# A change to a kernel

A Trainium2 kernel in Tile. Each change is traced through the code before it is run; then its result is given, and at the end why.

## The inputs

From the reference program:

~~~python
D_MODEL = 1024
BATCH = 1
SEQ = 256
DEPTH = 1
CHUNK = 64
GMLP_BLOCK = 128
GMLP_GROUPS = 4
GMLP_WIDTH = D_MODEL
GMLP_GROUP_DIM = GMLP_WIDTH // GMLP_GROUPS
SB_HEADS = 16
SB_HEAD_DIM = 64
SB_WIDTH = SB_HEADS * SB_HEAD_DIM
SB_QBLOCK = 128
D_FF = 2816
N_BRANCHES = 2
D_IN = 2 * GMLP_WIDTH + 3 * SB_WIDTH + N_BRANCHES * D_MODEL
EPS = 1e-6
DEPTH_2 = 2
N_HEADS = 16
HEAD_DIM = D_MODEL // N_HEADS
D_FF_2 = 4 * D_MODEL
N_A_LAYERS = DEPTH_2 // 2
N_B_LAYERS = DEPTH_2 - N_A_LAYERS
MOBA_BLOCK = 256
MOBA_TOPK = 3
MOBA_Q_CHUNK = 16
FOX_Q_BLOCK = 128
RMS_EPS = 1e-6
NEG_INF = -1e30
_drawn_inputs = setup_inputs
def setup_inputs(seed=0):
    out = dict(first_inputs(seed))
    for name, value in second_inputs(seed + 1).items():
        if name != "x":
            out[name + "_2"] = value
    return out
def setup_inputs(seed=0):
    import zlib
    import numpy as np
    out = dict(_drawn_inputs(seed))
    spreads = {}
    factors = {'b_gate': 5.164,
     'gmlp_ln_g': 4.17,
     'gmlp_ln_b': 3.738,
     'ff2_norm': 2.975,
     'attn_norm_2': 8.0,
     'kv_norm_2': 8.0,
     'mlp_norm_2': 3.553,
     'final_norm_2': 2.854}
    for name, (base, spread) in spreads.items():
        noise = np.random.default_rng([zlib.crc32(name.encode()), seed]).standard_normal(out[name].shape)
        drawn = base * np.exp(spread * noise) if base else spread * noise
        out[name] = __import__('jax').numpy.asarray(drawn.astype(out[name].dtype))
    for name, factor in factors.items():
        out[name] = (out[name] * factor).astype(out[name].dtype)
    return out
~~~

## The kernel

This version passes the check below.

~~~python
from contextlib import ExitStack
import concourse.bass as bass
import concourse.tile as tile
from concourse import mybir
from concourse._compat import with_exitstack
F32 = mybir.dt.float32
F32R = mybir.dt.float32r
BF = mybir.dt.bfloat16
I32 = mybir.dt.int32
AF = mybir.ActivationFunctionType
OP = mybir.AluOpType
AX = mybir.AxisListType
D = 1024
T = 256
DFF = 2816
DFF2 = 4096
EPS = 1e-6
NEG = -1e30
RAW = 6
HI = 5
LO = 4
class Group:
    def __init__(self, ring, srcs, ktiles, xin, tok=False, stagger=False):
        self.ring, self.srcs, self.ktiles, self.xin = ring, srcs, ktiles, xin
        self.tok, self.stagger = tok, stagger
        self.width = sum(c for _, _, c in srcs)
        self.banks = self.width // 256
        self.kph = 1024 // self.width
        self.ps = None
@with_exitstack
def decoder_kernel(
    ctx: ExitStack,
    tc: tile.TileContext,
    x, ff1_norm, ff1_w_gate, ff1_w_up, ff1_w_down, mix_norm, w_in, b_gate, gmlp_ln_g, gmlp_ln_b,
    gmlp_w_s, gmlp_b_s, w_branch_a, w_branch_b, w_out, ff2_norm, ff2_w_gate, ff2_w_up,
    ff2_w_down, final_norm, attn_norm_2, moba_w_qkv_2, fox_w_q_2, w_o_2, kv_norm_2, w_kv_2,
    w_f_2, b_f_2, mlp_norm_2, w_up_2, w_down_2, final_norm_2,
    out,
):
    nc = tc.nc
    V, S, PE = nc.vector, nc.scalar, nc.tensor
    consts = ctx.enter_context(tc.tile_pool(name="consts", bufs=1))
    raws = ctx.enter_context(tc.tile_pool(name="raws", bufs=RAW))
    whis = ctx.enter_context(tc.tile_pool(name="whis", bufs=HI))
    wlos = ctx.enter_context(tc.tile_pool(name="wlos", bufs=LO))
    big = ctx.enter_context(tc.tile_pool(name="big", bufs=1))
    tmps = ctx.enter_context(tc.tile_pool(name="tmps", bufs=9))
    smalls = ctx.enter_context(tc.tile_pool(name="smalls", bufs=4))
    psum = ctx.enter_context(tc.tile_pool(name="psum", bufs=4, space=bass.MemoryType.PSUM))
    ctx.enter_context(tc.manual_schedule())
    def slot(i, shape, dt=F32, name="slot"):
        return big.tile(shape, dt, name=f"{name}{i}", tag=f"s{i}")
    def temp(dt=F32, name="tmp"):
        return tmps.tile([128, 768], dt, name=name, tag="tmp")
    def bank(ring):
        return psum.tile([128, 512], F32, name=f"ps{ring}", tag=f"ps{ring}")
    def raw32(ap):
        return ap.bitcast(F32)
    def v2(ap):
        return ap.rearrange("p (a b) -> p a b", a=2)
    def bc2(ap):
        return ap[:, None, :].to_broadcast([128, 2, T])
    halves, units, events, before = [], [], {}, {}
    def at(u, fn, *a):
        events.setdefault(int(u), []).append((fn, a))
    def pre(u, fn, *a):
        before.setdefault(int(u), []).append((fn, a))
    def add(g):
        g.u0 = len(units)
        hs = []
        for k0 in range(0, g.ktiles, g.kph):
            hs.append(len(halves))
            halves.append((g, k0))
        n = len(hs) - (2 if g.stagger else 0)
        units.extend((g, [h]) for h in hs[:n])
        if g.stagger:
            units.append((g, hs[n:]))
        g.u1 = len(units) - 1
        return g
    raw_t, hi_t, lo_t = {}, {}, {}
    state = {"hi": 0, "lo": 0, "dma": 0}
    def issue_dma():
        h = state["dma"]
        if h >= len(halves):
            return
        state["dma"] += 1
        g, k0 = halves[h]
        t = raws.tile([128, g.kph, g.width], F32, name="raw", tag="raw")
        raw_t[h] = t
        off = 0
        for ap, c0, cols in g.srcs:
            ld = ap.shape[1]
            nc.sync.dma_start(
                t[:, :, off:off + cols],
                bass.AP(tensor=ap.tensor, offset=ap.offset + k0 * 128 * ld + c0,
                        ap=[[ld, 128], [128 * ld, g.kph], [1, cols]]))
            off += cols
    def split_hi(n):
        while state["hi"] <= min(n, len(halves) - 1):
            h = state["hi"]
            state["hi"] += 1
            hi_t[h] = whis.tile([128, 1024], F32R, name="whi", tag="whi")
            S.activation(hi_t[h], raw_t[h].rearrange("p k c -> p (k c)"), AF.Copy)
    def split_lo(n):
        while state["lo"] <= min(n, len(halves) - 1):
            h = state["lo"]
            state["lo"] += 1
            lo_t[h] = wlos.tile([128, 1024], F32R, name="wlo", tag="wlo")
            V.tensor_sub(lo_t[h], raw_t.pop(h).rearrange("p k c -> p (k c)"), raw32(hi_t[h]))
            issue_dma()
    def unit_mm(u):
        g, hs = units[u]
        if g.ps is None:
            g.ps = [bank(g.ring) for _ in range(g.banks)]
            g.started = [False] * g.banks
        seq = [(h, kl) for h in hs for kl in range(g.kph)]
        def mm(b, dst, lhsT, rhs, stop):
            PE.matmul(dst, lhsT, rhs, start=not g.started[b], stop=stop, skip_group_check=True)
            g.started[b] = True
        def ws(h, kl, b):
            k = halves[h][1] + kl
            last = k == g.ktiles - 1
            for j in range(2):
                nt = 2 * b + j
                col = kl * g.width + nt * 128
                wh, wl = hi_t[h][:, col:col + 128], lo_t[h][:, col:col + 128]
                xh, xl = g.xin(k, nt)
                dst = g.ps[b][:, j * T:(j + 1) * T]
                mm(b, dst, wh, xh, False)
                mm(b, dst, wh, xl, False)
                mm(b, dst, wl, xh, last and j == 1)
        def tsm(h, kl, tok):
            k = halves[h][1] + kl
            last = k == g.ktiles - 1
            nch = g.width // 512
            xh, xl = g.xin(k, 0)
            xh, xl = xh[:, tok * 128:(tok + 1) * 128], xl[:, tok * 128:(tok + 1) * 128]
            for ch in range(nch):
                col = kl * g.width + ch * 512
                b = tok * nch + ch
                mm(b, g.ps[b], xh, hi_t[h][:, col:col + 512], False)
                mm(b, g.ps[b], xh, lo_t[h][:, col:col + 512], False)
            for ch in range(nch):
                col = kl * g.width + ch * 512
                b = tok * nch + ch
                mm(b, g.ps[b], xl, hi_t[h][:, col:col + 512], last)
        fn, n = (tsm, 2) if g.tok else (ws, g.banks)
        if len(hs) > 1:
            for b in range(n):
                for h, kl in seq:
                    fn(h, kl, b)
        else:
            for h, kl in seq:
                for b in range(n):
                    fn(h, kl, b)
    jp = consts.tile([128, 128], I32)
    nc.gpsimd.iota(jp, pattern=[[1, 128]], base=0, channel_multiplier=-1)
    ident = consts.tile([128, 128], F32)
    V.tensor_scalar(ident, jp, 0.0, None, op0=OP.is_equal)
    x_in = slot(0, [128, 2, D], name="xin")
    gains = consts.tile([128, 128], F32)
    V.memset(gains, 0.0)
    gains0 = tmps.tile([128, 768], F32, name="gains0", tag="tmp")
    V.memset(gains0[:, :128], 0.0)
    def rows(ap, r, n, dst=gains):
        S.dma_start(dst[r:r + n, :128], bass.AP(tensor=ap.tensor, offset=ap.offset, ap=[[128, n], [1, 128]]))
    for t in range(2):
        for hf in range(2):
            nc.sync.dma_start(
                x_in[:, t, hf * 512:(hf + 1) * 512],
                bass.AP(tensor=x.tensor, offset=x.offset + t * 128 * D + hf * 512, ap=[[D, 128], [1, 512]]))
    rows(ff1_norm, 0, 8, gains0)
    G_FF1, G_MIX, G_FF2, G_FIN, G_AT, G_KV, G_MLP, G_BG = 0, 8, 16, 24, 32, 48, 56, 72
    rows(mix_norm, G_MIX, 8)
    rows(ff2_norm, G_FF2, 8)
    rows(final_norm, G_FIN, 8)
    rows(attn_norm_2, G_AT, 16)
    rows(kv_norm_2, G_KV, 8)
    rows(mlp_norm_2, G_MLP, 16)
    rows(b_gate, G_BG, 16)
    bs_bc = consts.tile([128, 4, 128], F32)
    w_s = consts.tile([128, 4, 128], F32)
    wf_raw = consts.tile([128, 8, 16], F32)
    bf_col = consts.tile([16, 1], F32)
    S.dma_start(w_s, bass.AP(tensor=gmlp_w_s.tensor, offset=gmlp_w_s.offset,
                             ap=[[128, 128], [128 * 128, 4], [1, 128]]))
    S.dma_start(bs_bc, bass.AP(tensor=gmlp_b_s.tensor, offset=gmlp_b_s.offset,
                               ap=[[0, 128], [128, 4], [1, 128]]))
    S.dma_start(wf_raw, bass.AP(tensor=w_f_2.tensor, offset=w_f_2.offset,
                                ap=[[16, 128], [128 * 16, 8], [1, 16]]))
    S.dma_start(bf_col, bass.AP(tensor=b_f_2.tensor, offset=b_f_2.offset, ap=[[1, 16], [1, 1]]))
    gcol = consts.tile([128, 128], F32)
    gfa = consts.tile([128, 8], F32)
    ones = consts.tile([128, 128], F32)
    V.memset(ones, 1.0)
    eps = consts.tile([128, 1], F32)
    V.memset(eps, EPS)
    one = ones[:, 0:1]
    zero = consts.tile([128, 1], F32)
    V.memset(zero, 0.0)
    xT = consts.tile([128, 8, T], F32)
    identb = consts.tile([128, 128], BF)
    maskS = consts.tile([128, 2, 128], BF)
    tri = consts.tile([128, 128], F32R)
    nones = consts.tile([128, 128], F32R)
    dist = consts.tile([128, 384], F32)
    maskA = consts.tile([128, 384], F32)
    wmT = consts.tile([128, 4, 128], F32)
    def late_consts():
        V.tensor_copy(identb, ident)
        for j in range(2):
            V.tensor_scalar(maskS[:, j, :], jp, 0.0, NEG, op0=OP.is_le, op1=OP.mult)
        V.tensor_scalar(tri, jp, 0.0, -1.0, op0=OP.is_le, op1=OP.mult)
        V.tensor_scalar(nones, ones, -1.0, None, op0=OP.mult)
        V.tensor_scalar(dist[:, 256:384], jp, -1.0, None, op0=OP.mult)
        V.tensor_copy(dist[:, 128:256], dist[:, 256:384])
        V.tensor_scalar(dist[:, 0:128], dist[:, 256:384], 128.0, None, op0=OP.add)
        V.memset(maskA[:, 0:128], 0.0)
        V.tensor_scalar(maskA[:, 128:256], jp, 0.0, NEG, op0=OP.is_gt, op1=OP.mult)
        V.tensor_scalar(maskA[:, 256:384], jp, 0.0, NEG, op0=OP.is_gt, op1=OP.mult)
    def w_s_prep(ring):
        p = bank(ring)
        for g in range(4):
            PE.transpose(p[:, g * 128:(g + 1) * 128], w_s[:, g, :], ident)
        V.tensor_copy(wmT, p.rearrange("p (g t) -> p g t", g=4))
        V.memset(wmT[64:128, :, 0:64], 0.0)
    def hn_tiles():
        return (big.tile([128, 8, T], F32R, name="hnh", tag="hnh"),
                big.tile([128, 8, T], F32R, name="hnl", tag="hnl"))
    def scaled(dst, src, cols, k):
        hh, hl = dst
        S.activation(hh[:, k, :], src, AF.Copy, scale=cols[:, k:k + 1])
        V.scalar_tensor_tensor(hl[:, k, :], src, cols[:, k:k + 1], raw32(hh[:, k, :]),
                               op0=OP.mult, op1=OP.subtract)
    def split(hi, lo, src):
        S.activation(hi, src, AF.Copy)
        V.tensor_sub(lo, src, raw32(hi))
    def resid(g, alpha, outs, banks):
        for b in banks:
            xb = xT[:, 2 * b:2 * b + 2, :]
            V.scalar_tensor_tensor(xb, v2(g.ps[b]), alpha, xb, op0=OP.mult, op1=OP.add)
            for k in (2 * b, 2 * b + 1):
                for (hh, _), cols in outs:
                    S.activation(hh[:, k, :], xT[:, k, :], AF.Copy, scale=cols[:, k:k + 1])
        for b in banks:
            for k in (2 * b, 2 * b + 1):
                for (hh, hl), cols in outs:
                    V.scalar_tensor_tensor(hl[:, k, :], xT[:, k, :], cols[:, k:k + 1], raw32(hh[:, k, :]),
                                           op0=OP.mult, op1=OP.subtract)
    R = {}
    def squares(cols=None):
        sq = []
        for b in range(4):
            t = temp(name="sq")
            if cols is None:
                S.activation(v2(t[:, :512]), xT[:, 2 * b:2 * b + 2, :], AF.Square)
            else:
                for j in range(2):
                    k = 2 * b + j
                    S.activation(t[:, j * T:(j + 1) * T], xT[:, k, :], AF.Square, scale=cols[:, k:k + 1])
            sq.append(t[:, :512])
        return sq
    def add_up(acc, sq):
        V.tensor_add(sq[0], sq[0], sq[1])
        V.tensor_add(sq[2], sq[2], sq[3])
        V.tensor_add(sq[0], sq[0], sq[2])
        V.tensor_add(acc, sq[0][:, :T], sq[0][:, T:])
    def norm_at(u, ring, two=False, cols=False):
        n = 512 if two else T
        def a():
            R["sq"] = squares()
            R["acc"] = smalls.tile([128, 2, T], F32, name="acc", tag="acc", bufs=1)
        def b():
            add_up(R["acc"][:, 0, :], R["sq"])
            if two:
                R["sq"] = squares(gcol[:, G_FIN:G_FIN + 8])
        def b2():
            add_up(R["acc"][:, 1, :], R["sq"])
        def c():
            p = bank(ring)
            R["p"] = p
            PE.matmul(p[:, :n], ones, R["acc"].rearrange("p a t -> p (a t)")[:, :n], start=True, stop=True)
            r = smalls.tile([128, T], F32, name="rstd", tag="rstd", bufs=2)
            S.activation(r, p[:, :T], AF.Sqrt, bias=eps, scale=1.0 / D)
            R["r"] = r
        def d():
            r = R["r"]
            V.reciprocal(r, r)
            if two:
                r2 = smalls.tile([128, T], F32, name="rstd2", tag="rstd", bufs=2)
                V.tensor_mul(r2, r, r)
                V.tensor_mul(r2, r2, R["p"][:, T:])
                S.activation(r2, r2, AF.Sqrt, bias=eps, scale=1.0 / D)
                R["r2"] = r2
            else:
                e(r)
        def d2():
            r, r2 = R["r"], R["r2"]
            V.reciprocal(r2, r2)
            V.tensor_mul(r2, r2, r)
            e(r2)
        def d3(ks):
            for k in ks:
                V.scalar_tensor_tensor(xT[:, k, :], xT[:, k, :], gcol[:, G_FIN + k:G_FIN + k + 1], R["r"],
                                       op0=OP.mult, op1=OP.mult)
        def e(r):
            R["bc"] = r
            if cols:
                rq = smalls.tile([128, T], F32, name="rq", tag="rq", bufs=1)
                V.tensor_scalar(rq, r, 0.125, None, op0=OP.mult)
                R["q"] = rq
        def f():
            r = R["bc"]
            p = bank(ring)
            for t in range(2):
                PE.transpose(p[:, t * 128:(t + 1) * 128], r[:, t * 128:(t + 1) * 128], ident)
            rc = smalls.tile([128, 2], F32, name="rcol", tag="rcol", bufs=2)
            V.tensor_copy(rc, p[:, :T].rearrange("p (t c) -> p t c", t=2)[:, :, 0])
            R["col"] = rc
        at(u + 1, a)
        at(u + 2, b)
        if two:
            at(u + 3, b2)
        v = u + 4 if two else u + 3
        at(v, c)
        at(v + 1, d)
        if two:
            at(v + 2, d2)
            for i in range(4):
                at(v + 3 + i, d3, (2 * i, 2 * i + 1))
            v += 1
        if cols:
            at(v + 2, f)
    def colsof(base, i=0):
        return gcol[:, base + 8 * i:base + 8 * i + 8]
    A, B = "A", "B"
    cur = {}
    def hn_in(k, nt):
        return cur["hn"][0][:, k, :], cur["hn"][1][:, k, :]
    def fixed_in(name):
        def f(k, nt):
            h, l = cur[name]
            assert (id(h), k) in ready, (name, k)
            return h[k // 8][:, k % 8, :], l[k // 8][:, k % 8, :]
        return f
    ready = set()
    def hidden(name, his, los):
        def mk():
            cur[name] = ([slot(i, [128, 8, T], F32R, name=name + "h") for i in his],
                         [slot(i, [128, 8, T], F32R, name=name + "l") for i in los])
        return mk
    def hid(name, nt):
        h, l = cur[name]
        return h[nt // 8][:, nt % 8:nt % 8 + 2, :], l[nt // 8][:, nt % 8:nt % 8 + 2, :]
    def put_hidden(u, name, nt, src, fin=None):
        hv, lv = hid(name, nt)
        def lo():
            V.tensor_sub(lv, src, raw32(hv))
            ready.update((id(cur[name][0]), nt + j) for j in range(2))
        S.activation(hv, src, AF.Copy)
        pre(u + 1, lo)
    def swiglu_evac(u, g, n0, bg, bu, name):
        r = bc2(R["bc"])
        t, w = temp(name="gt"), temp(name="ut")
        tv, uv = v2(t[:, :512]), v2(w[:, :512])
        V.tensor_mul(tv, v2(g.ps[bg]), r)
        V.tensor_mul(uv, v2(g.ps[bu]), r)
        S.activation(tv, tv, AF.Silu)
        def b():
            V.tensor_mul(uv, uv, tv)
            put_hidden(u + 1, name, n0, uv)
        pre(u + 1, b)
    def ffn(ring, name, wg, wu, wd, his, los):
        other = {A: B, B: A}
        r, first = ring, None
        for i in range(6):
            c0 = 512 * i
            w = min(512, DFF - c0)
            g = add(Group(r, [(wg, c0, w), (wu, c0, w)], 8, hn_in))
            if first is None:
                first = g
                at(g.u0, hidden(name, his, los))
                norm_at(g.u0, other[r])
            nb = g.banks // 2
            for b in range(nb):
                at(g.u1 + b, swiglu_evac, g.u1 + b, g, 4 * i + 2 * b, b, nb + b, name)
            r = other[r]
        return add(Group(r, [(wd, 0, D)], DFF // 128, fixed_in(name), stagger=True))
    g1, u1, d1 = ff1_w_gate[0], ff1_w_up[0], ff1_w_down[0]
    ff1 = ffn(A, "ffa", g1, u1, d1, (1, 2, 3), (4, 5, 6))
    def resid_to(g, alpha, bases):
        def f():
            outs = []
            cur["hn"] = hn_tiles()
            outs.append((cur["hn"], bases[0]()))
            if len(bases) > 1:
                cur["hn2"] = (slot(6, [128, 8, T], F32R, name="kvh"), slot(7, [128, 8, T], F32R, name="kvl"))
                outs.append((cur["hn2"], bases[1]()))
            resid(g, alpha, outs, (0, 1))
            at(g.u1 + 1, resid, g, alpha, outs, (2, 3))
        at(g.u1, f)
    resid_to(ff1, 0.5, [lambda: colsof(G_MIX)])
    win = w_in[0]
    gates = [add(Group((B, A)[i], [(win, 5120 + i * D, D)], 8, hn_in)) for i in range(2)]
    norm_at(gates[0].u0, A, cols=True)
    at(gates[0].u0 + 1, late_consts)
    at(gates[0].u0 + 1, w_s_prep, A)
    lnp = {}
    def ln_load():
        lnp["t"] = slot(2, [128, 2, D], name="lnp")
        for i, ap in enumerate((gmlp_ln_g, gmlp_ln_b)):
            S.dma_start(lnp["t"][:, i, :], bass.AP(tensor=ap.tensor, offset=ap.offset, ap=[[0, 128], [1, D]]))
    at(gates[0].u0 + 3, ln_load)
    def gate_evac(g, i, b):
        if b == 0:
            cur["gate", i] = slot((0, 7)[i], [128, 8, T], name="gate")
        t = temp(name="gl")
        V.tensor_mul(v2(t[:, :512]), v2(g.ps[b]), bc2(R["bc"]))
        for j in range(2):
            nt = 2 * b + j
            S.activation(cur["gate", i][:, nt, :], t[:, j * T:(j + 1) * T], AF.Sigmoid,
                         bias=gcol[:, G_BG + 8 * i + nt:G_BG + 8 * i + nt + 1])
    for i, g in enumerate(gates):
        for b in range(4):
            at(g.u1 + (b + 1) // 2, gate_evac, g, i, b)
    gv = add(Group(B, [(win, D, D)], 8, hn_in, tok=True))
    gu = add(Group(A, [(win, 0, D)], 8, hn_in))
    def gv_evac(b):
        if b == 0:
            cur["gv"] = slot(8, [128, 2, D], name="gv")
        t, ch = divmod(b, 2)
        S.activation(cur["gv"][:, t, ch * 512:(ch + 1) * 512], gv.ps[b], AF.Gelu, scale=R["col"][:, t:t + 1])
    def gu_evac(b):
        if b == 0:
            cur["u"] = slot(1, [128, 8, T], name="u")
        t = temp(name="ul")
        V.tensor_mul(v2(t[:, :512]), v2(gu.ps[b]), bc2(R["bc"]))
        S.activation(cur["u"][:, 2 * b:2 * b + 2, :], v2(t[:, :512]), AF.Gelu)
    def ln_stats():
        mv = smalls.tile([128, 8, 2], F32, name="mv", tag="mv", bufs=1)
        for i in range(8):
            t, g = divmod(i, 4)
            st = smalls.tile([128, 6], F32, name="st", tag="st", bufs=4)
            V.bn_stats(st, cur["gv"][:, t, g * 256:(g + 1) * 256])
            V.bn_aggr(mv[:, i, :], st)
        rs = smalls.tile([128, 8], F32, name="lnr", tag="lnr", bufs=1)
        S.activation(rs, mv[:, :, 1], AF.Sqrt, bias=eps, scale=1.0)
        V.reciprocal(rs, rs)
        lnp["mv"], lnp["rs"] = mv, rs
    def ln_apply(hf, t):
        for g in (2 * hf, 2 * hf + 1):
            i = 4 * t + g
            xg = cur["gv"][:, t, g * 256:(g + 1) * 256]
            V.tensor_scalar(xg, xg, lnp["mv"][:, i, 0:1], lnp["rs"][:, i:i + 1],
                            op0=OP.subtract, op1=OP.mult)
        c = slice(hf * 512, (hf + 1) * 512)
        xt = cur["gv"][:, t, c]
        V.tensor_mul(xt, xt, lnp["t"][:, 0, c])
        V.tensor_add(xt, xt, lnp["t"][:, 1, c])
    def spatial_pe(b):
        p = bank(A)
        cur["sp", b] = p
        for j in range(2):
            ct = 2 * b + j
            for n in range(2):
                PE.matmul(p[:, (2 * j + n) * 128:(2 * j + n + 1) * 128],
                          cur["gv"][:, n, ct * 128:(ct + 1) * 128], wmT[:, b, :], start=True, stop=True)
    def spatial_evac(b):
        if b == 0:
            cur["ya"] = (slot(3, [128, 8, T], F32R, name="yah"), slot(4, [128, 8, T], F32R, name="yal"))
        t = temp(name="sm")
        V.tensor_add(t[:, :512].rearrange("p (a b) -> p a b", a=4),
                     cur["sp", b].rearrange("p (a b) -> p a b", a=4),
                     bs_bc[:, b, None, :].to_broadcast([128, 4, 128]))
        V.tensor_mul(v2(t[:, :512]), v2(t[:, :512]), cur["u"][:, 2 * b:2 * b + 2, :])
        split(cur["ya"][0][:, 2 * b:2 * b + 2, :], cur["ya"][1][:, 2 * b:2 * b + 2, :], v2(t[:, :512]))
    for b in range(4):
        at(gv.u1 + (b + 1) // 2, gv_evac, b)
        at(gu.u1 + (b + 1) // 2, gu_evac, b)
    pre(gu.u1 + 3, ln_stats)
    for i in range(4):
        pre(gu.u1 + 4 + i, ln_apply, i // 2, i % 2)
    for b in range(4):
        at(gu.u1 + 6 + b // 2 * 2, spatial_pe, b)
        pre(gu.u1 + 7 + b // 2 * 2, spatial_evac, b)
    def qk_evac(u, g, gi, slots):
        qk = slot(slots[gi % 2], [128, 4, 2, T], F32R, name="qk")
        ts = []
        cur.pop(("qk", gi), None)
        for i in range(2):
            t = v2(temp(name="qkt")[:, :512])
            V.tensor_mul(t, v2(g.ps[i]), bc2(R["q"] if i == 0 else R["bc"]))
            S.activation(qk[:, 2 * i], t, AF.Copy)
            ts.append(t)
        def b():
            for i in range(2):
                V.tensor_sub(qk[:, 2 * i + 1], ts[i], raw32(qk[:, 2 * i]))
            cur["qk", gi] = qk
        pre(u + 1, b)
    def v_evac(g, ch, s):
        if ch == 0:
            cur["v"] = slot(s, [128, 2, D], name="v")
        for t in range(2):
            S.activation(cur["v"][:, t, ch * 512:(ch + 1) * 512], g.ps[t], AF.Copy, scale=R["col"][:, t:t + 1])
    def qkv_groups(ring, wq, q0, wk, k0, wv, v0, kin, slots, vslot, wait=0):
        def xin(k, nt):
            return hn_in(k, nt) if nt < 2 else kin(k, nt)
        qs = []
        def qk(gi):
            g = add(Group(ring, [(wq, q0 + 256 * gi, 256), (wk, k0 + 256 * gi, 256)], 8, xin))
            g.ev = max(g.u1, qs[0].u0 + wait + gi if qs else g.u0 + wait)
            at(g.ev, qk_evac, g.ev, g, gi, slots)
            qs.append(g)
        def vg(ch):
            g = add(Group(ring, [(wv, v0 + 512 * ch, 512)], 8, kin, tok=True))
            at(g.u1, v_evac, g, ch, vslot)
            vs.append(g)
        vs = []
        qk(0)
        qk(1)
        vg(0)
        qk(2)
        vg(1)
        qk(3)
        return qs, vs
    def pair_units(qs, vs, step, lag, first=1):
        us = []
        for p in range(8):
            u = max(qs[p // 2].ev + 1, vs[p // 4].u1 + 1 - lag, qs[0].u0 + first)
            if us:
                u = max(u, us[-1] + step)
            us.append(u)
        return us
    def qk_of(p):
        qk = cur["qk", p // 2]
        return [qk[:, i, p % 2, :] for i in range(4)]
    def pv(u, p, w, O, name):
        vv = cur["v"]
        for h in range(2):
            c = (2 * p + h) * 64
            PE.matmul(O[64 * h:64 * h + 64, 0:256], vv[:, 0, c:c + 64], w[:, h * 384:h * 384 + 256],
                      start=True, stop=False, skip_group_check=True)
        for h in range(2):
            c = (2 * p + h) * 64
            PE.matmul(O[64 * h:64 * h + 64, 128:256], vv[:, 1, c:c + 64], w[:, h * 384 + 256:h * 384 + 384],
                      start=False, stop=True, skip_group_check=True)
        oh, ol = cur[name]
        S.activation(oh[0][:, p, :], O[:, 0:256], AF.Copy)
        V.tensor_sub(ol[0][:, p, :], O[:, 0:256], raw32(oh[0][:, p, :]))
        ready.add((id(oh), p))
    def scores(banks, c, n, left, right, cl, cr, start):
        for i, j in ((0, 0), (0, 1), (1, 0)):
            for h in range(2):
                rw = slice(64 * h, 64 * h + 64)
                PE.matmul(banks[h][:, c:c + n], left[i][rw, cl:cl + 128], right[j][rw, cr:cr + n],
                          start=start and i + j == 0, stop=i == 1, skip_group_check=True)
    sb = {}
    def stick_1(ring, p):
        qh, ql, kh, kl = qk_of(p)
        hb = [bank(ring), bank(ring)]
        sb[p] = hb
        scores(hb, 0, 256, (kh, kl), (qh, ql), 0, 0, True)
        scores(hb, 256, 128, (kh, kl), (qh, ql), 128, 128, False)
        a = temp(name="za")
        for h in range(2):
            PE.matmul(v2(hb[h])[:, :, 0:128], identb, maskS, start=False, stop=True, skip_group_check=True)
            V.tensor_scalar(a[:, h * 384:h * 384 + 384], hb[h][:, :384], 30.0, None, op0=OP.min)
        sb[p, "a"] = a
    def stick_2(p):
        a = sb[p, "a"]
        S.activation(a, a, AF.Exp)
        S.activation(a, a, AF.Ln, bias=one)
    def stick_2b(p):
        hb = sb[p]
        a = sb[p, "a"]
        for h in range(2):
            ah = a[:, h * 384:h * 384 + 384]
            V.tensor_max(ah, hb[h][:, :384], ah)
        h, l = temp(F32R, name="sph"), temp(F32R, name="spl")
        S.activation(h, a, AF.Copy)
        sb[p, "s"] = (h, l)
    def stick_2c(p):
        h, l = sb[p, "s"]
        V.tensor_sub(l, sb[p, "a"], raw32(h))
    def stick_3(p):
        hb = sb[p]
        w = temp(name="sw")
        for h in range(2):
            o = h * 384
            for i, s in enumerate(sb[p, "s"]):
                PE.matmul(hb[h][:, :384], tri, s[:, o:o + 384], start=False, stop=False, skip_group_check=True)
            for i, s in enumerate(sb[p, "s"]):
                PE.matmul(hb[h][:, 128:256], nones, s[:, o + 256:o + 384], start=False, stop=i == 1,
                          skip_group_check=True)
            S.activation(w[:, o:o + 384], hb[h][:, :384], AF.Exp)
        sb[p, "w"] = w
    def stick_4(u, p):
        pv(u, p, sb[p, "w"], sb[p][0], "yb")
    qs, vs = qkv_groups(B, win, 2048, win, 3072, win, 4096, hn_in, (6, 8), 5)
    at(qs[0].u1, hidden("yb", (1,), (2,)))
    brA = [add(Group(B, [(w_branch_a[0], 512 * i, 512)], 8,
                     lambda k, nt: (cur["ya"][0][:, k, :], cur["ya"][1][:, k, :]))) for i in range(2)]
    brB = add(Group(B, [(w_branch_b[0], 0, D)], 8, fixed_in("yb"), stagger=True))
    pus = pair_units(qs, vs, 3, 3, 10)
    at(pus[0], S.preload_act_table_set, "natural_log_exp_and_others")
    for p, u in enumerate(pus):
        at(u, stick_1, A, p)
        at(u, stick_2, p)
        pre(u + 1, stick_2b, p)
        pre(u + 2, stick_2c, p)
        at(u + 3, stick_3, p)
        at(u + 4, stick_4, u + 4, p)
    def brA_evac(g, i, b):
        n0 = 4 * i + 2 * b
        ga = cur["gate", 0][:, n0:n0 + 2, :]
        V.tensor_mul(ga, ga, v2(g.ps[b]))
    for i, g in enumerate(brA):
        for b in range(2):
            at(g.u1, brA_evac, g, i, b)
    def brB_evac():
        cur["mg"] = ([slot(3, [128, 8, T], F32R, name="mgh")], [slot(4, [128, 8, T], F32R, name="mgl")])
        ts = []
        def lo(b):
            V.tensor_sub(hid("mg", 2 * b)[1], ts[b], raw32(hid("mg", 2 * b)[0]))
            ready.update((id(cur["mg"][0]), 2 * b + j) for j in range(2))
        for b in range(4):
            tv = v2(temp(name="mt")[:, :512])
            V.tensor_mul(tv, cur["gate", 1][:, 2 * b:2 * b + 2, :], v2(brB.ps[b]))
            if b:
                lo(b - 1)
            V.tensor_add(tv, tv, cur["gate", 0][:, 2 * b:2 * b + 2, :])
            S.activation(hid("mg", 2 * b)[0], tv, AF.Copy)
            ts.append(tv)
        lo(3)
    at(brB.u1, brB_evac)
    wout = add(Group(A, [(w_out[0], 0, D)], 8, fixed_in("mg"), stagger=True))
    resid_to(wout, 1.0, [lambda: colsof(G_FF2)])
    ff2 = ffn(B, "ffb", ff2_w_gate[0], ff2_w_up[0], ff2_w_down[0], (5, 6, 7), (8, 0, 1))
    resid_to(ff2, 0.5, [lambda: gfa])
    def soft_0(p, bias):
        sb[p, "b"] = [temp(name="bt") for _ in range(2)]
        for h in range(2):
            bias(2 * p + h, sb[p, "b"][h])
    def soft_1(ring, p):
        qh, ql, kh, kl = qk_of(p)
        hb = [bank(ring), bank(ring)]
        sb[p] = hb
        scores(hb, 0, 256, (qh, ql), (kh, kl), 128, 0, True)
        scores(hb, 256, 128, (qh, ql), (kh, kl), 0, 0, False)
        s = temp(name="sc")
        mx = smalls.tile([128, 4], F32, name="mx", tag="mx", bufs=3)
        for h in range(2):
            bt = sb[p, "b"][h]
            for j, (a, b) in enumerate(((0, 256), (256, 384))):
                V.tensor_tensor_reduce(s[:, h * 384 + a:h * 384 + b], hb[h][:, a:b], bt[:, a:b], scale=1.0,
                                       scalar=-3e38, op0=OP.add, op1=OP.max,
                                       accum_out=mx[:, 2 * h + j:2 * h + j + 1])
        V.tensor_scalar(mx, mx, -1.0, None, op0=OP.mult)
        sb[p, "s"] = (s, mx)
    def soft_2(p):
        s, mx = sb[p, "s"]
        sm = smalls.tile([128, 4], F32, name="sm", tag="smx", bufs=3)
        V.memset(sm, 0.0)
        cols = ((0, 256), (256, 384), (384, 640), (640, 768))
        for i, (a, b) in enumerate(cols):
            S.activation(s[:, a:b], s[:, a:b], AF.Exp, bias=mx[:, i:i + 1], accum_out=sm[:, i:i + 1])
        sb[p, "m"] = sm
    def soft_2b(p):
        s, sm = sb[p, "s"][0], sb[p, "m"]
        V.reciprocal(sm, sm)
        for i, (a, b) in enumerate(((0, 256), (256, 384), (384, 640), (640, 768))):
            V.tensor_scalar(s[:, a:b], s[:, a:b], sm[:, i:i + 1], None, op0=OP.mult)
    def soft_3(p):
        hb = sb[p]
        s = sb[p, "s"][0]
        w = temp(name="pw")
        for h in range(2):
            o = h * 384
            PE.transpose(hb[h][:, 0:128], s[:, o + 256:o + 384], ident)
            PE.transpose(hb[h][:, 128:256], s[:, o:o + 128], ident)
            PE.transpose(hb[h][:, 256:384], s[:, o + 128:o + 256], ident)
        S.activation(w[:, :384], hb[0][:, :384], AF.Copy)
        V.tensor_copy(w[:, 384:], hb[1][:, :384])
        sb[p, "w"] = w
    def soft_4(u, p, name):
        pv(u, p, sb[p, "w"], sb[p][0], name)
    slopes = [2.0 ** (-8.0 * (i + 1) / 16) for i in range(16)]
    def moba_bias(h, bt):
        V.scalar_tensor_tensor(bt[:, :384], dist, -slopes[h], maskA, op0=OP.mult, op1=OP.add)
    def fox_bias(h, bt):
        ncb = cur["ncb"][h // 8][:, h % 8, :]
        ct = cur["ct"]
        V.scalar_tensor_tensor(bt[:, :256], ncb, ct[:, 1, h:h + 1], maskA[:, :256], op0=OP.add, op1=OP.add)
        V.scalar_tensor_tensor(bt[:, 256:384], ncb[:, :128], ct[:, 0, h:h + 1], maskA[:, 256:],
                               op0=OP.add, op1=OP.add)
    def soft_attention(qs, vs, ring, name, bias, first):
        for p, u in enumerate(pair_units(qs, vs, 2, 2, first)):
            pre(u, soft_0, p, bias)
            at(u, soft_1, ring, p)
            at(u, soft_2, p)
            pre(u + 1, soft_2b, p)
            at(u + 2, soft_3, p)
            at(u + 3, soft_4, u + 3, p, name)
    def mlp(ring, name, w, his, los):
        other = {A: B, B: A}
        r = ring
        for i in range(4):
            g = add(Group(r, [(w, D * i, D)], 8, hn_in))
            if i == 0:
                at(g.u0, hidden(name, his, los))
                norm_at(g.u0, other[r])
            def evac(g=g, i=i, b=0):
                t = temp(name="rl")
                tv = v2(t[:, :512])
                V.scalar_tensor_tensor(tv, v2(g.ps[b]), 0.0, bc2(R["bc"]), op0=OP.max, op1=OP.mult)
                S.activation(tv, tv, AF.Square)
                pre(g.u1 + b + 1, put_hidden, g.u1 + b + 1, name, 8 * i + 2 * b, tv)
            for b in range(4):
                at(g.u1 + b, evac, g, i, b)
            r = other[r]
        return r
    wqkv = moba_w_qkv_2[0]
    qs, vs = qkv_groups(A, wqkv, 0, wqkv, D, wqkv, 2 * D, hn_in, (3, 4), 2, wait=7)
    norm_at(qs[0].u0, B, two=True, cols=True)
    at(qs[0].u1, hidden("oa", (5,), (6,)))
    wo = add(Group(A, [(w_o_2[0], 0, D)], 8, fixed_in("oa"), stagger=True))
    soft_attention(qs, vs, B, "oa", moba_bias, 8)
    resid_to(wo, 1.0, [lambda: colsof(G_MLP)])
    r = mlp(B, "ma", w_up_2[0], (7, 8, 0, 1), (2, 3, 4, 5))
    dn = add(Group(r, [(w_down_2[0], 0, D)], 32, fixed_in("ma"), stagger=True))
    resid_to(dn, 1.0, [lambda: colsof(G_AT, 1), lambda: colsof(G_KV)])
    def kv_in(k, nt):
        return cur["hn2"][0][:, k, :], cur["hn2"][1][:, k, :]
    qs, vs = qkv_groups(A, fox_w_q_2[0], 0, w_kv_2, 0, w_kv_2, D, kv_in, (0, 1), 8, wait=5)
    norm_at(qs[0].u0, B, cols=True)
    fx = {}
    def fox_f0():
        fx["wf"] = wf = slot(2, [128, 2, 8, 128], F32R, name="wf")
        nc.gpsimd.memset(raw32(wf), 0.0)
        split(wf[:, 0, :, 0:16], wf[:, 1, :, 0:16], wf_raw)
        fx["sel"] = sel = slot(3, [128, 16, 128], F32R, name="sel")
        V.tensor_copy(sel, ident[:, 0:16, None].to_broadcast([128, 16, 128]))
    def fox_f1():
        wf = fx["wf"]
        p = bank(B)
        for k in range(8):
            h, l = kv_in(k, 0)
            PE.matmul(p[:, :T], wf[:, 0, k, :], h, start=k == 0, stop=False, skip_group_check=True)
            PE.matmul(p[:, :T], wf[:, 0, k, :], l, start=False, stop=False, skip_group_check=True)
            PE.matmul(p[:, :T], wf[:, 1, k, :], h, start=False, stop=k == 7, skip_group_check=True)
        fx["p"] = p
    def fox_f2():
        f = temp(name="f")
        a = temp(name="fa")
        V.memset(f[:16, :128], 0.0)
        V.memset(a[:16, :128], 0.0)
        fv, av = f[:16, 128:384], a[:16, 128:384]
        V.tensor_mul(fv, fx["p"][:16, :T], R["bc"][:16, :])
        V.tensor_scalar(fv, fv, bf_col[:, 0:1], None, op0=OP.add)
        V.tensor_scalar(av, fv, -30.0, None, op0=OP.max)
        S.activation(av, av, AF.Exp, scale=-1.0)
        S.activation(av, av, AF.Ln, bias=one[:16])
        fx["f"] = (f, a)
    def fox_f2b():
        f, a = fx["f"]
        fv, av = f[:16, 128:384], a[:16, 128:384]
        V.scalar_tensor_tensor(fv, av, -1.0, fv, op0=OP.mult, op1=OP.min)
        src, dst = f, a
        n = 1
        while n < T:
            V.tensor_add(dst[:16, 128:384], src[:16, 128:384], src[:16, 128 - n:384 - n])
            src, dst = dst, src
            n *= 2
        fx["c"] = src[:16, 128:384]
    def fox_f3():
        fx["cpad"] = cpad = temp(name="cpad")
        V.memset(cpad[:, :512], 0.0)
        V.tensor_copy(cpad[:16, :T], fx["c"])
        V.tensor_scalar(cpad[:16, T:512], cpad[:16, :T], -1.0, None, op0=OP.mult)
        ch, cl = temp(F32R, name="cph"), temp(F32R, name="cpl")
        split(ch[:, :T], cl[:, :T], cpad[:, T:512])
        fx["cc"] = (fx["sel"], ch, cl)
    def fox_f3b():
        cpad = fx["cpad"]
        p = bank(B)
        for t in range(2):
            PE.transpose(p[:, t * 128:(t + 1) * 128], cpad[:, t * 128:(t + 1) * 128], ident)
        ct = smalls.tile([128, 2, 16], F32, name="ct", tag="ct", bufs=1)
        V.tensor_copy(ct, p[:, :T].rearrange("p (t c) -> p t c", t=2)[:, :, 0:16])
        cur["ct"] = ct
        cur["ncb"] = [slot(4, [128, 8, T], name="ncb"), slot(5, [128, 8, T], name="ncb")]
    def fox_f4(j):
        sel, ch, cl = fx["cc"]
        for b in range(2 * j, 2 * j + 2):
            p = bank(B)
            for i in range(2):
                h = 2 * b + i
                for c, s in enumerate((ch, cl)):
                    PE.matmul(p[:, i * T:(i + 1) * T], sel[:, h, :], s[:, :T], start=c == 0, stop=c == 1,
                              skip_group_check=True)
            dst = cur["ncb"][b // 4][:, 2 * b % 8:2 * b % 8 + 2, :]
            if b % 2:
                V.tensor_copy(dst, v2(p))
            else:
                S.activation(dst, v2(p), AF.Copy)
    u = qs[0].u0
    at(u, fox_f0)
    at(u + 2, fox_f1)
    at(u + 5, S.preload_act_table_set, "natural_log_exp_and_others")
    at(u + 5, fox_f2)
    pre(u + 7, fox_f2b)
    pre(u + 8, fox_f3)
    at(u + 8, fox_f3b)
    for j in range(4):
        at(u + 9 + j, fox_f4, j)
    at(u + 11, hidden("ob", (2,), (3,)))
    wo = add(Group(A, [(w_o_2[1], 0, D)], 8, fixed_in("ob"), stagger=True))
    soft_attention(qs, vs, B, "ob", fox_bias, 12)
    resid_to(wo, 1.0, [lambda: colsof(G_MLP, 1)])
    r = mlp(B, "mb", w_up_2[1], (8, 0, 1, 4), (5, 6, 7, 3))
    last = add(Group(r, [(w_down_2[1], 0, D)], 32, fixed_in("mb"), tok=True, stagger=True))
    fin = {}
    def x_back():
        fin["x"] = slot(2, [128, 2, D], name="xtok")
        fin["g"] = big.tile([128, D], F32, name="fing", tag="hnh")
        fin["sq"] = big.tile([128, D], F32, name="finsq", tag="hnl")
        S.dma_start(fin["g"], bass.AP(tensor=final_norm_2.tensor, offset=final_norm_2.offset,
                                      ap=[[0, 128], [1, D]]))
        for b in range(4):
            t, hf = divmod(b, 2)
            p = bank(A)
            for k in range(4):
                PE.transpose(p[:, k * 128:(k + 1) * 128], xT[:, hf * 4 + k, t * 128:(t + 1) * 128], ident)
            V.tensor_copy(fin["x"][:, t, hf * 512:(hf + 1) * 512], p)
    at(last.u0 + 6, x_back)
    def finish():
        for t in range(2):
            ss = smalls.tile([128, 2], F32, name="ss", tag="ss", bufs=2)
            V.memset(ss, 0.0)
            xt = fin["x"][:, t, :]
            for hf in range(2):
                xh = xt[:, hf * 512:(hf + 1) * 512]
                V.tensor_add(xh, xh, last.ps[2 * t + hf])
                S.activation(fin["sq"][:, hf * 512:(hf + 1) * 512], xh, AF.Square, accum_out=ss[:, hf:hf + 1])
            r = smalls.tile([128, 1], F32, name="fr", tag="fr", bufs=2)
            V.tensor_add(r, ss[:, 0:1], ss[:, 1:2])
            S.activation(r, r, AF.Sqrt, bias=eps, scale=1.0 / D)
            V.reciprocal(r, r)
            for hf in range(2):
                xh = xt[:, hf * 512:(hf + 1) * 512]
                V.scalar_tensor_tensor(xh, xh, r, fin["g"][:, hf * 512:(hf + 1) * 512], op0=OP.mult, op1=OP.mult)
                (nc.sync if hf else S).dma_start(
                    bass.AP(tensor=out.tensor, offset=out.offset + t * 128 * D + hf * 512,
                            ap=[[D, 128], [1, 512]]), xh)
    at(last.u1, finish)
    for _ in range(RAW):
        issue_dma()
    p = bank(A)
    PE.transpose(p[:, :128], gains0[:, :128], ident)
    V.tensor_copy(gcol[:, 0:8], p[:, 0:8])
    cur["hn"] = hn_tiles()
    xps = []
    for b in range(4):
        p = bank(B)
        xps.append(p)
        for j in range(2):
            k = 2 * b + j
            for t in range(2):
                PE.transpose(p[:, j * T + t * 128:j * T + (t + 1) * 128], x_in[:, t, k * 128:(k + 1) * 128], ident)
        for j in range(2):
            S.activation(cur["hn"][0][:, 2 * b + j, :], p[:, j * T:(j + 1) * T], AF.Copy,
                         scale=gcol[:, 2 * b + j:2 * b + j + 1])
        if b == 0:
            split_hi(0)
        for j in range(2):
            k = 2 * b + j
            V.scalar_tensor_tensor(cur["hn"][1][:, k, :], p[:, j * T:(j + 1) * T], gcol[:, k:k + 1],
                                   raw32(cur["hn"][0][:, k, :]), op0=OP.mult, op1=OP.subtract)
        if b == 0:
            split_lo(0)
    def x_keep():
        for b in range(4):
            if b % 2:
                V.tensor_copy(xT[:, 2 * b:2 * b + 2, :], v2(xps[b]))
            else:
                S.activation(xT[:, 2 * b:2 * b + 2, :], v2(xps[b]), AF.Copy)
    events.setdefault(0, []).insert(0, (x_keep, ()))
    def all_gains():
        p = bank(B)
        PE.transpose(p[:, :128], gains, ident)
        V.tensor_copy(gcol[:, 8:128], p[:, 8:128])
        V.tensor_mul(gfa, gcol[:, G_FIN:G_FIN + 8], gcol[:, G_AT:G_AT + 8])
    at(4, all_gains)
    for u in range(len(units)):
        for fn, a in before.get(u, []):
            fn(*a)
        split_hi(units[u][1][0] + HI - 2)
        split_lo(units[u][1][0] + LO - 2)
        unit_mm(u)
        for fn, a in events.get(u, []):
            fn(*a)
    for u in sorted(events):
        assert u < len(units), u
_INS = [
    "x", "ff1_norm", "ff1_w_gate", "ff1_w_up", "ff1_w_down", "mix_norm", "w_in", "b_gate", "gmlp_ln_g",
    "gmlp_ln_b", "gmlp_w_s", "gmlp_b_s", "w_branch_a", "w_branch_b", "w_out", "ff2_norm", "ff2_w_gate",
    "ff2_w_up", "ff2_w_down", "final_norm", "attn_norm_2", "moba_w_qkv_2", "fox_w_q_2", "w_o_2",
    "kv_norm_2", "w_kv_2", "w_f_2", "b_f_2", "mlp_norm_2", "w_up_2", "w_down_2", "final_norm_2",
]
_OUTS = [((1, 256, 1024), "float32")]
def kernel(**inputs):
    import numpy as _np
    import concourse.bacc as _bacc
    import concourse.tile as _tile
    from concourse import mybir as _mybir
    from concourse.bass_utils import run_bass_kernel_spmd as _run
    nc = _bacc.Bacc("TRN2", target_bir_lowering=False, num_devices=1)
    arrays, args = {}, []
    for name in _INS:
        a = _np.ascontiguousarray(inputs[name])
        arrays[f"in_{name}_dram"] = a
        args.append(nc.dram_tensor(f"in_{name}_dram", a.shape, _mybir.dt.from_np(a.dtype), kind="ExternalInput").ap())
    for i, (shape, dtype) in enumerate(_OUTS):
        dt = _mybir.dt.from_np(_np.dtype(dtype))
        args.append(nc.dram_tensor(f"out_{i}_dram", shape, dt, kind="ExternalOutput").ap())
    with _tile.TileContext(nc) as tc:
        decoder_kernel(tc, *args)
    r = _run(nc, [arrays], core_ids=[0])
    got = tuple(r.results[0][f"out_{i}_dram"] for i in range(len(_OUTS)))
    return got[0]
~~~

## The check

Each version is built for the chip and then run in the instruction-level simulator with its race detector on. The run must end, and the outputs must be finite and agree with the reference within bounds. A version can fail by a data race, a semaphore race, a deadlock, NaN or inf, wrong values, a read of memory that it has not written, or a refusal by the build. The simulator fills memory that was never written with NaN and refuses most reads of bytes that still belong to an earlier tile. Tile gives a tile its slot at its first write; tiles of one tag take their slots in the order in which the code first writes them, while other ready work may be reordered; a deadlock over slots is found when the kernel is built. The race detector takes semaphore waits and drains, with what follows from them, as order. Queue order serves between TensorE's matmuls and transposes, except in the row-tile case below; on another engine it does not order a compute instruction's write after an earlier compute instruction's read, whatever the distance. It also counts as data races, when nothing orders them, two engines on one PSUM bank and 32-partition quadrant, reads included; two matmuls from different row tiles of one tiling mode into one bank and quadrant; and two Pool instructions in which different Q7 cores both read or both write the same 16 partitions, the cores being counted from each operand's start partition. A wait on an engine's compute instruction covers its earlier compute instructions. Most reads of SBUF or PSUM bytes last written under another tensor's name are refused, padding included.

## Change 1, to the kernel above

~~~diff
--- before.py
+++ after.py
@@ -153,6 +153,8 @@
             for h, kl in seq:
                 for b in range(n):
                     fn(h, kl, b)
+    gains0 = tmps.tile([128, 768], F32, name="gains0", tag="tmp")
+    V.memset(gains0[:, :128], 0.0)
     jp = consts.tile([128, 128], I32)
     nc.gpsimd.iota(jp, pattern=[[1, 128]], base=0, channel_multiplier=-1)
     ident = consts.tile([128, 128], F32)
@@ -160,10 +162,8 @@
     x_in = slot(0, [128, 2, D], name="xin")
     gains = consts.tile([128, 128], F32)
     V.memset(gains, 0.0)
-    gains0 = tmps.tile([128, 768], F32, name="gains0", tag="tmp")
-    V.memset(gains0[:, :128], 0.0)
     def rows(ap, r, n, dst=gains):
-        S.dma_start(dst[r:r + n, :128], bass.AP(tensor=ap.tensor, offset=ap.offset, ap=[[128, n], [1, 128]]))
+        nc.sync.dma_start(dst[r:r + n, :128], bass.AP(tensor=ap.tensor, offset=ap.offset, ap=[[128, n], [1, 128]]))
     for t in range(2):
         for hf in range(2):
             nc.sync.dma_start(
@@ -171,24 +171,24 @@
                 bass.AP(tensor=x.tensor, offset=x.offset + t * 128 * D + hf * 512, ap=[[D, 128], [1, 512]]))
     rows(ff1_norm, 0, 8, gains0)
     G_FF1, G_MIX, G_FF2, G_FIN, G_AT, G_KV, G_MLP, G_BG = 0, 8, 16, 24, 32, 48, 56, 72
-    rows(mix_norm, G_MIX, 8)
-    rows(ff2_norm, G_FF2, 8)
-    rows(final_norm, G_FIN, 8)
-    rows(attn_norm_2, G_AT, 16)
-    rows(kv_norm_2, G_KV, 8)
-    rows(mlp_norm_2, G_MLP, 16)
-    rows(b_gate, G_BG, 16)
     bs_bc = consts.tile([128, 4, 128], F32)
     w_s = consts.tile([128, 4, 128], F32)
     wf_raw = consts.tile([128, 8, 16], F32)
     bf_col = consts.tile([16, 1], F32)
-    S.dma_start(w_s, bass.AP(tensor=gmlp_w_s.tensor, offset=gmlp_w_s.offset,
-                             ap=[[128, 128], [128 * 128, 4], [1, 128]]))
-    S.dma_start(bs_bc, bass.AP(tensor=gmlp_b_s.tensor, offset=gmlp_b_s.offset,
-                               ap=[[0, 128], [128, 4], [1, 128]]))
-    S.dma_start(wf_raw, bass.AP(tensor=w_f_2.tensor, offset=w_f_2.offset,
-                                ap=[[16, 128], [128 * 16, 8], [1, 16]]))
-    S.dma_start(bf_col, bass.AP(tensor=b_f_2.tensor, offset=b_f_2.offset, ap=[[1, 16], [1, 1]]))
+    def load_consts():
+        rows(mix_norm, G_MIX, 8)
+        rows(ff2_norm, G_FF2, 8)
+        rows(final_norm, G_FIN, 8)
+        rows(attn_norm_2, G_AT, 16)
+        rows(kv_norm_2, G_KV, 8)
+        rows(mlp_norm_2, G_MLP, 16)
+        rows(b_gate, G_BG, 16)
+        for dst, ap, pat in (
+                (w_s, gmlp_w_s, [[128, 128], [128 * 128, 4], [1, 128]]),
+                (bs_bc, gmlp_b_s, [[0, 128], [128, 4], [1, 128]]),
+                (wf_raw, w_f_2, [[16, 128], [128 * 16, 8], [1, 16]]),
+                (bf_col, b_f_2, [[1, 16], [1, 1]])):
+            nc.sync.dma_start(dst, bass.AP(tensor=ap.tensor, offset=ap.offset, ap=pat))
     gcol = consts.tile([128, 128], F32)
     gfa = consts.tile([128, 8], F32)
     ones = consts.tile([128, 128], F32)
@@ -855,6 +855,7 @@
     at(last.u1, finish)
     for _ in range(RAW):
         issue_dma()
+    S.preload_act_table(AF.Copy)
     p = bank(A)
     PE.transpose(p[:, :128], gains0[:, :128], ident)
     V.tensor_copy(gcol[:, 0:8], p[:, 0:8])
@@ -890,7 +891,8 @@
         PE.transpose(p[:, :128], gains, ident)
         V.tensor_copy(gcol[:, 8:128], p[:, 8:128])
         V.tensor_mul(gfa, gcol[:, G_FIN:G_FIN + 8], gcol[:, G_AT:G_AT + 8])
-    at(4, all_gains)
+    at(4, load_consts)
+    at(10, all_gains)
     for u in range(len(units)):
         for fn, a in before.get(u, []):
             fn(*a)
~~~

### Trace

1. The diff, hunk by hunk.
 - `gains0` (pool `tmps`, tag `tmp`, [128, 768] F32) and its memset move ahead of `jp`.
 - `rows` issues from `nc.sync` instead of `S`.
 - Seven `rows` calls into `gains` and four loads into `w_s`, `bs_bc`, `wf_raw`, `bf_col` move into `load_consts`, on `nc.sync`.
 - `S.preload_act_table(AF.Copy)` is added before the first transpose.
 - `load_consts` takes event 4. `all_gains` moves from event 4 to event 10; it takes one PSUM tile of tag `psB`, reads `gains` and writes `gcol[:, 8:128]` and `gfa`.

2. `gains0`: who writes the bytes that the transpose reads? `V.memset(gains0[:, :128], 0.0)` covers 128 by 128, and `rows(ff1_norm, 0, 8, gains0)` then writes rows 0 to 7. `PE.transpose(p[:, :128], gains0[:, :128], ident)` reads exactly that square. Memset, DMA and transpose touch one tile, so Tile's tracking orders them. It is still the first `tmp` tile written. This closes.

3. `rows` on sync: is the pattern legal? The destination is n partitions by 128 contiguous fp32, and the source is `[[128, n], [1, 128]]`. A plain copy from SP is HWDGE, as the Trainium skill's DMA page allows. Transfer size does not change. Closed.

4. `load_consts` names. `G_MIX` to `G_BG` are bound before the function runs, and `w_s`, `bs_bc`, `wf_raw` and `bf_col` are allocated above it. The four patterns equal the removed ones. Do the destinations match in shape? `w_s` [128, 4, 128] against counts 128, 4, 128; `wf_raw` [128, 8, 16] against 128, 8, 16; `bf_col` [16, 1] against 16, 1; `bs_bc` against 128, 4, 128. All match.

5. Unit numbers for the first FFN. Groups i = 0 to 4 have width 1024, so `kph` is 1, `banks` 4, and there are 8 units each: 0-7, 8-15, 16-23, 24-31, 32-39. Group 5 has width 512, `kph` 2, and 4 units: 40-43. The down group has 22 k-tiles at `kph` 1; staggered, that is 20 units plus one, 44-64. Rings start at A and follow `r = other[r]`: group 0 is A, group 1 is B, group 2 is A, group 3 is B, group 4 is A, group 5 is B, down is A.

6. Are the late constants in time? `resid_to(ff1, ...)` reads `colsof(G_MIX)` at event 64, after event 10. `w_s_prep` runs at event 66, with `w_s` loaded at event 4. `bs_bc` is read by `spatial_evac`, `wf_raw` and `bf_col` by the fox stages, all later. `gfa` is read at the end of ff2. Every write precedes its first read in code order, so neither a NaN read nor stale gains follow.

7. The `nc.sync` queue at event 4: could the loads block the raw stream? They depend only on the early `V.memset(gains, 0.0)`; the other four destinations have no earlier accessor. They interleave with raw loads but wait on nothing late. Closed.

8. `S.preload_act_table(AF.Copy)` sits before the first `S.activation`. It has no tile operand, and its neighbours on ScalarE are Copy activations. The builder's body for that name is not printed, while the sibling `preload_act_table_set` is used elsewhere on `S`. Nothing printed refuses it.

9. PSUM ring B up to unit 10. `psum` has `bufs=4`, so tag `psB` has four slots. The tiles in write order are:
 - four `xps` tiles, last read by `x_keep` at event 0;
 - one norm tile from `norm_at(0, B)` in `c` at event 3, last read by the Sqrt there;
 - group 1's four tiles, from `g.ps = [bank(g.ring) for _ in range(g.banks)]` at unit 8.
 The first five are finished early, so group 1 takes all four slots. At unit 8 every bank b is written, as `ws` runs for b in 0..3.

10. In the old placement, event 4 asked for `bank(B)` while group 0 on ring A was accumulating, so a B slot was free. In the new placement, `all_gains` at event 10 executes `p = bank(B)` and `PE.transpose(p[:, :128], gains, ident)` in the middle of group 1. This is a fifth live `psB` tile. Which slot can it take?

11. Group 1's tiles are released only after their last accessors. `swiglu_evac` reads banks 0 and 2 at event 15 and banks 1 and 3 at event 16. Those reads need the matmuls of units 11 to 15, since k runs 0 to 7 over units 8 to 15. After unit 10 only k = 0, 1, 2 are done, so no slot frees at event 10.

12. Could the transpose wait while units 11 to 15 go first? The code enters `tc.manual_schedule()`, and the transpose is written on `PE` between unit 10's and unit 11's matmuls. The Trainium skill's TensorE page says that matmuls start and complete in program order and that only LDWEIGHTS is pulled ahead. Under `tc.manual_schedule()`, a waiting transpose holds the later matmuls written behind it on `PE`. The cycle is: transpose waits for a `psB` slot; slot waits for `swiglu_evac` at 15; evac waits for matmuls at units 11-15; those matmuls stand behind the transpose.

13. Would reordering by the scheduler break it? Units 11 to 15 write existing tiles, so a scheduler free to move them could. The name `manual_schedule` and the other helper banks argue against that: `norm_at` takes `other[r]`, `w_s_prep` takes A while the gates start on B, and `x_back` takes A while the last group holds B. Each helper avoids a ring whose four banks are live, and event 10 does not.

14. Weighing. Constants, shapes and reads come out in order (steps 2 to 8). The fault is the fifth `psB` tile at event 10, with all four slots held by group 1 until work queued behind it. It does not depend on timing and is met while slots are placed, before any value is computed. The remaining doubt is whether the builder moves the matmuls ahead. The forecast is a deadlock over PSUM slots, found at the build.

Verdict before the run: it deadlocks (chance of passing: 9 in 100).

### Result

The version deadlocked.

~~~text
DeadlockException: Deadlock detected!
Tile psB_595 (needed by I-596, InstMatmult from kernel.py::891) is waiting for a slot of tag 'psB' (without tag= or offset=, a tile's tag is its name) of pool 'psum' (bufs=4); all of that tag's slots are held by psB_496, psB_497, psB_498, psB_499.
Tile raw_603 (needed by I-604, InstDMACopy from kernel.py::93) is waiting for a slot of tag 'raw' (without tag= or offset=, a tile's tag is its name) of pool 'raws' (bufs=6); all of that tag's slots are held by raw_393, raw_424, raw_455, raw_493, raw_536, raw_568.
Tile whi_661 (needed by I-662, InstActivation from kernel.py::103) is waiting for a slot of tag 'whi' (without tag= or offset=, a tile's tag is its name) of pool 'whis' (bufs=5); all of that tag's slots are held by whi_489, whi_532, whi_564, whi_599, whi_630.
If the tiles on a line above must be live at the same time, raise bufs= for their tag or give some of them another tag.
  line 928, in kernel: with _tile.TileContext(nc) as tc:
~~~

## Trying a fix

Steps 10 to 12 found it. psB_595, needed by I-596 at line 891, is the bank of `all_gains`; psB_496 to psB_499 are group 1's four. The raw_603 and whi_661 waits follow from it. The repair needs a ring with a free slot at event 10: A.

~~~diff
--- before.py
+++ after.py
@@ -888,5 +888,5 @@
     events.setdefault(0, []).insert(0, (x_keep, ()))
     def all_gains():
-        p = bank(B)
+        p = bank(A)
         PE.transpose(p[:, :128], gains, ident)
         V.tensor_copy(gcol[:, 8:128], p[:, 8:128])
~~~

Ring A is idle at event 10: group 0's banks are last read at events 7 and 8, and group 2 first writes its four at unit 16. The new tile is released by the copy beside its transpose, so group 2 still gets four slots. The transpose now waits only for the loads issued at event 4. The remaining risk is a fault hidden behind the deadlock, in the moved loads or the table preload; the order of writes and reads of the constants argues against one. Chance of passing: 92 in 100.

The patched version passed the check.

The run confirms that ring A has room at event 10 and that nothing hidden failed; the patched version was not run on a chip. The patch cures the fault and gives up no part of the change. The forecast's "waits only for the loads issued at event 4" is false: the transpose also reads `ident` and the memset rows of `gains`, and its slot needs an earlier `psA` tile's last read. No other place needs mending.

## Why change 1 failed

When all slots of a tag are held, a new tile can get one only if the last use of some holder does not depend on work queued behind the new tile's own first writer. The slot count comes from `bufs=4`; the order comes from the code under `tc.manual_schedule()`. Before the change, `at(4, all_gains)` protected these lines: group 0 was accumulating on ring A, and ring B's earlier tiles had their last reads at events 0 and 3.

On a chip. The build stops while the instructions are being ordered, so no program exists and nothing reaches a chip.

The trace in hindsight. The forecast was right, and by the true cause. Steps 9 to 12 decided it, and they hold on a recount of units, rings and events. Step 13 leaned on the name `manual_schedule` for the doubt whether later matmuls could move ahead, and step 8 on an unprinted body of `preload_act_table`. The failing run settles the first: the cycle was not broken by moving them. The second is settled as far as this check goes, since the patched version keeps that call and passes.

To carry over. When code that takes a tile is moved in a manually scheduled kernel, list which tiles of that tag are live at the new place. If they hold all the slots, ask whether at least one of them has a last use that does not depend on work queued behind the new tile's first writer.
